# A change to a kernel

A Trainium2 kernel in raw Bass. Each change is traced through the code before it is run; then its result is given, and at the end why.

## The inputs

From the reference program:

~~~python
D_MODEL = 1024
BATCH = 1
SEQ = 256
DEPTH = 1
MEM_LEN = 256
EPS = 1e-6
HG_HEADS = 4
HG_FDIM = 128
HG_IDIM = 128
HG_WIDTH = HG_HEADS * HG_IDIM
GLA_HEADS = 4
GLA_KDIM = 64
GLA_VDIM = 128
GLA_WIDTH = GLA_HEADS * GLA_VDIM
GLA_GATE_RANK = 16
GLA_GATE_NORMALIZER = 16.0
MIX_WIDTH = HG_WIDTH + GLA_WIDTH
CHUNK = 64
IN_SPLITS = (HG_HEADS * HG_FDIM,
             HG_HEADS * HG_FDIM,
             HG_WIDTH,
             HG_WIDTH,
             GLA_HEADS * GLA_KDIM,
             GLA_HEADS * GLA_KDIM,
             GLA_WIDTH,
             GLA_WIDTH,
             GLA_GATE_RANK)
IN_WIDTH = sum(IN_SPLITS)
XA_HEADS = 4
XA_HDIM = D_MODEL // XA_HEADS
N_EXPERTS = 32
TOP_K = 4
D_EXPERT = D_MODEL
SWIGLU_LIMIT = 7.0
SWIGLU_ALPHA = 1.702
MOE_BLOCK = 256
kernel_name = "hybrid_hgrn2_gla_xattn_moe"
_drawn_inputs = setup_inputs
def setup_inputs(seed: int = 0) -> dict:
    key = jax.random.key(seed)
    ks = jax.random.split(key, 24)
    f32 = jnp.float32
    nrm = lambda k, shape, scale: jax.random.normal(k, shape, f32) * scale
    gain = lambda k, shape: 1.0 + 0.05 * jax.random.normal(k, shape, f32)
    L, D, E, F = DEPTH, D_MODEL, N_EXPERTS, D_EXPERT
    return {
        "x": nrm(ks[0], (BATCH, SEQ, D), 1.0),
        "mem": nrm(ks[1], (BATCH, MEM_LEN, D), 1.0),
        "norm_mix_w": gain(ks[2], (L, D)),
        "w_in": nrm(ks[3], (L, D, IN_WIDTH), D ** -0.5),
        "hg_lb_logits": nrm(ks[4], (L + 1, HG_HEADS * HG_FDIM), 0.1),
        "hg_onorm_w": gain(ks[5], (L, HG_IDIM)),
        "gla_w_gk2": nrm(ks[6], (L, GLA_GATE_RANK, GLA_HEADS * GLA_KDIM), GLA_GATE_RANK ** -0.5),
        "gla_b_gk": nrm(ks[7], (L, GLA_HEADS * GLA_KDIM), 0.1),
        "gla_onorm_w": gain(ks[8], (L, GLA_VDIM)),
        "w_out": nrm(ks[9], (L, MIX_WIDTH, D), MIX_WIDTH ** -0.5),
        "norm_xa_w": gain(ks[10], (L, D)),
        "norm_mem_w": gain(ks[11], (L, D)),
        "w_xq": nrm(ks[12], (L, D, D), D ** -0.5),
        "w_xkv": nrm(ks[13], (L, D, 2 * D), D ** -0.5),
        "w_xo": nrm(ks[14], (L, D, D), D ** -0.5),
        "norm_moe_w": gain(ks[15], (L, D)),
        "w_router": nrm(ks[16], (L, D, E), D ** -0.5),
        "b_router": nrm(ks[17], (L, E), 0.01),
        "w_gate_up": nrm(ks[18], (L, E, D, 2 * F), D ** -0.5),
        "b_gate_up": nrm(ks[19], (L, E, 2 * F), 0.01),
        "w_down": nrm(ks[20], (L, E, F, D), F ** -0.5),
        "b_down": nrm(ks[21], (L, E, D), 0.01),
        "norm_final_w": gain(ks[22], (D,)),
    }
def setup_inputs(seed=0):
    import zlib
    import numpy as np
    out = dict(_drawn_inputs(seed))
    spreads = {}
    factors = {'hg_lb_logits': 3.645,
     'norm_xa_w': 8.0,
     'b_gate_up': 8.0,
     'b_down': 8.0,
     'b_router': 3.085}
    for name, (base, spread) in spreads.items():
        noise = np.random.default_rng([zlib.crc32(name.encode()), seed]).standard_normal(out[name].shape)
        drawn = base * np.exp(spread * noise) if base else spread * noise
        out[name] = __import__('jax').numpy.asarray(drawn.astype(out[name].dtype))
    for name, factor in factors.items():
        out[name] = (out[name] * factor).astype(out[name].dtype)
    return out
~~~

## The kernel

This version passes the check below. Parts that the changes do not touch are left out, as marked.

~~~python
from contextlib import ExitStack
import numpy as np
import concourse.bass as bass
from concourse import mybir
F32 = mybir.dt.float32
BF16 = mybir.dt.bfloat16
I32 = mybir.dt.int32
U32 = mybir.dt.uint32
ALU = mybir.AluOpType
ACT = mybir.ActivationFunctionType
AX = mybir.AxisListType
P = 128
D = 1024
T = 256
NT = T // P
KT = D // P
# ... lines 17 to 30 left out
ROWS = 64
MAXB = T // ROWS
# ... lines 33 to 36 left out
QUARTER = D // 4
ROWS_PER = 4
WIDE = 2
DOWN_ROWS = KT // DOWN_CHUNKS
# ... lines 41 to 47 left out
SLOT = 4096
IN_PARTS = {(E - 1, CHUNKS - 2): 4, (E - 1, CHUNKS - 1): 2, (1, 2): 2, (1, 3): 3, (1, 5): 2}
PIECES = [(0, 0, D // 2), (0, D // 2, D), (1, 0, D // 2), (1, D // 2, 3 * D // 4), (1, 3 * D // 4, D)]
CUTS = 3
# ... lines 52 to 60 left out
PW = 512
SLOTS = 6
PANELS = [("w_in", C_HF, "hf1"), ("w_in", C_HQ, "hq1"), ("w_in", C_GQ, "gsD"), ("w_in", C_HI, "hiD"),
          ("w_in", C_GV, "gvD"), ("w_in", C_HG, "hgD"), ("w_in", C_GG, "ggD"), ("w_xkv", 0, "xkD"),
          ("w_xkv", PW, "xk3b"), ("w_xkv", 2 * PW, "xv01"), ("w_out", 0, "outaD"), ("w_out", PW, "outbD"),
          ("w_xkv", 3 * PW, "xv11"), ("w_xq", 0, "xqaD"), ("w_xq", PW, "xqbD"), ("w_xo", 0, "xo01"), ("w_xo", PW, "xo11")]
LEVELS = [1, 2, 4, 8, 16, 32, 64, 128]
SEVEN = ["gs", "hi", "gv", "hg", "gg", "xk", "outa", "outb", "xqa", "xqb"]
# ... lines 69 to 76 left out
JOBS = (["xT00", "xT01", "hf0", "xT10", "xT11", "hf1", "glr", "rms_row"] + four("mT") + ["z", "hq0", "hq1", "fT0", "fT1", "b0", "b1", "b2"] + five("gs")
        + five("hi") + level_jobs(1) + five("gv") + level_jobs(2) + five("hg") + level_jobs(4)
# ... lines 79 to 82 left out
        + ["sc00", "sc10", "sc01", "sc11", "xv11", "pT0", "pT1", "pT2", "pT3", "pv0", "pv1", "pv2", "pv3"]
        + ["xo00", "xo10", "eT00", "xo01", "eT01", "router0", "eT10", "xo11a", "xo11", "eT11", "router1"])
SEMS = """quarter_joined rows_summed first_product seventh_product first_kept seventh_kept t1_ready t2_ready t3_ready t4_ready w_mix_in w_mem_in pads_zeroed glr_ready hT_scaled mem_in vec_in lb_in glr_in gk_bias_in router_in moe_row_in final_row_in down_bias_in gu_bias_in
# ... lines 86 to 92 stand in the diff
 scattered seeded out_squared final_row_ready weighed final_rms out_scaled out_ready stored""".split()
def build(nc, A, out):
    ctx = ExitStack()
    with ctx:
# ... lines 97 to 99 left out
        sem = {n: ctx.enter_context(nc.semaphore(n)) for n in SEMS}
# ... lines 101 to 105 left out
        chunk_in = [ctx.enter_context(nc.semaphore(f"chunk_in{k}")) for k in range(RING)]
        last_half_in = ctx.enter_context(nc.semaphore("last_half_in"))
        last_tile_in = [ctx.enter_context(nc.semaphore(f"last_tile_in{i}")) for i in range(2)]
        banks = [ctx.enter_context(nc.psum_tensor(f"bank{b}", [P, 512], F32)) for b in range(8)]
        ring = sb("ring", RING * SLOT)
        def part(slot, first, last):
            return ring[:, slot * SLOT + first:slot * SLOT + last]
# ... lines 113 to 116 left out
        region1, region2 = part(9, 0, 2048), part(9, 2048, 4096)
        x_res_t, region10 = part(10, 0, 2048), part(10, 2048, 4096)
        region7 = sb("region7", 3 * QT * T)
# ... lines 120 to 130 left out
        x_res = tm(x_res_t)
        hT, yT, aT = fm(region1), fm(region1), fm(region1)
        oT = region1[:, :].rearrange("p (t k i) -> p t k i", t=NT, k=KT)
        memT = fm(region2)
# ... lines 135 to 150 left out
        sel = region7[:, 0:NT * ROWS // 2].bitcast(BF16).rearrange("p (t r) -> p t r", t=NT)
        one_hot = region7[:, 64:64 + ROWS // 2].bitcast(BF16)
# ... lines 153 to 156 left out
        xbT, actT = (region7[:, c:c + KT * ROWS].rearrange("p (k r) -> p k r", r=ROWS) for c in (1024, 1536))
# ... lines 158 to 169 left out
        kept = {"gs": early, "hi": early, "gv": early, "hg": early, "gg": early, "xk": middle, "xqa": later, "xqb": later,
# ... lines 171 to 174 left out
            return [[rows[:, 4 * a:4 * a + 4, t * P:(t + 1) * P] for a in range(2)] for t in range(NT)]
        def blocks_of_panel(w):
# ... lines 177 to 183 stand in the diff
        R = r_t[:, :].rearrange("p (a k t) -> p a k t", a=2, t=T)
        qxT = fm(r_t)
        b_gu_raw = r_t[:, 0:2 * D]
        h2_parts = r_t[:, :].bitcast(BF16).rearrange("p (i t n) -> p i t n", i=3, t=NT)
        o_tok = r_t[:, 0:NT * D].rearrange("p (t n) -> p t n", n=D)
        S = s_t[:, :].rearrange("p (h a i) -> p h a i", h=2 * HEADS, a=3)
# ... lines 190 to 200 left out
        masks = row_t[:, 0:(len(LEVELS) - 1) * P].rearrange("p (l i) -> p l i", i=P)
        head_sum, pair_sum = (row_t[:, c:c + PAD] for c in ((len(LEVELS) - 1) * P, (len(LEVELS) - 1) * P + PAD))
# ... lines 203 to 208 stand in the diff
        hsq = stat[:, 16:32].rearrange("p (t h) -> p t h", t=NT)
        hrms = stat[:, 64:80].rearrange("p (t h) -> p t h", t=NT)
# ... lines 211 to 224 left out
        row_scales = stat[:, 16:16 + ROWS]
        all_ones = region7[:, 4480:4480 + P]
        def panel(n):
            return part(panel_slots[n % SLOTS], 0, SLOT).rearrange("p (k n) -> p k n", n=PW)
        def panel_of_job(name):
            return panel([p[2] for p in PANELS].index(name + "D"))
        def x_part(name, t, c):
            first = OUTS.index(name) * HALF + c * QUARTER
            return x_res[:, t, first:first + QUARTER]
        def into(name, t, c):
# ... lines 235 to 242 left out
            first = (0 if name in ("hi", "hg") else 512) + c * QUARTER
            return (v_tok if name in ("hi", "gv") else gates)[:, t, first:first + QUARTER]
# ... lines 245 to 268 left out
        out_tile = tm(part(1, 0, SLOT), 0)
# ... lines 270 to 276 left out
        def wait_taken(eng, job):
            n = JOBS.index(job)
            eng.wait_ge(bank_taken[n % 8], n // 8 + 1)
# ... lines 280 to 283 left out
        rank_psum, count_psum = bank_a[:, 0:NT * E], bank_d[0:E, NT * E:NT * E + 1]
# ... lines 285 to 290 left out
        def _(sp):
            def load_x(t):
                sp.dma_start(x_res[:, t, :], A["x"][0, t * P:(t + 1) * P, :]).then_inc(x_in[t], 16)
# ... lines 294 to 296 left out
            def panel_of(name, c0):
                src = weight[name][0, :, c0:c0 + PW]
                if name in ("w_in", "w_xkv"):
                    return src.rearrange("(p k) n -> p k n", k=KT)
                return src.rearrange("(k p) n -> p k n", p=P)
            load_x(0)
            sp.dma_start(w_mix, by_row(A["norm_mix_w"][0])).then_inc(sem["w_mix_in"], 16)
# ... lines 304 to 307 left out
            sp.dma_start(w_glr, A["w_in"][0, :, C_GLR:C_GLR + RANK].rearrange("(p k) n -> p k n", k=KT)).then_inc(sem["glr_in"], 16)
            sp.dma_start(mem_raw, A["mem"][0].rearrange("(t p) n -> p t n", p=P)).then_inc(sem["mem_in"], 16)
            sp.dma_start(w_mem, by_row(A["norm_mem_w"][0])).then_inc(sem["w_mem_in"], 16)
            sp.wait_ge(sem["pads_zeroed"], 1)
            for row in range(0, P, PAD):
                sp.dma_start(gk2[row:row + RANK, :], A["gla_w_gk2"][0]).then_inc(sem["glr_in"], 16)
            sp.dma_start(lb2, A["hg_lb_logits"].rearrange("(o a) n -> o a n", o=1).broadcast_to([P, 2, 512])).then_inc(sem["lb_in"], 16)
            sp.dma_start(gk_bias, A["gla_b_gk"].broadcast_to([P, 256])).then_inc(sem["gk_bias_in"], 16)
            for n, (name, c0, _) in enumerate(PANELS):
# ... lines 317 to 321 left out
                if n == 1:
                    sp.dma_start(w_moe, by_feature(A["norm_moe_w"][0])).then_inc(sem["vec_in"], 16)
                    sp.dma_start(w_xa, by_feature(A["norm_xa_w"][0])).then_inc(sem["vec_in"], 16)
                    sp.dma_start(onorm[:, 0:VD], A["hg_onorm_w"].broadcast_to([P, VD])).then_inc(sem["vec_in"], 16)
                    sp.dma_start(onorm[:, VD:2 * VD], A["gla_onorm_w"].broadcast_to([P, VD])).then_inc(sem["vec_in"], 16)
            def load_wide(e, k):
                rows, s = ROWS_PER * P, slot_of(e, k)
                if k < GU_CHUNKS:
                    src = A["w_gate_up"][0, e, k // 2 * rows:(k // 2 + 1) * rows, :].rearrange("(p a) n -> p (a n)", a=ROWS_PER)
                else:
                    src = A["w_down"][0, e].rearrange("(p a) n -> p (a n)", a=KT)
                sp.dma_start(part(s, 0, WIDE * SLOT), src).then_inc(chunk_in[s], 16)
            def source(e, k):
                if k < GU_CHUNKS:
                    rows, c0 = ROWS_PER * P, k % 2 * SLOT
                    src = A["w_gate_up"][0, e, k // 2 * rows:(k // 2 + 1) * rows, :].rearrange("(p a) n -> p (a n)", a=ROWS_PER)
                    return src[:, c0:c0 + SLOT]
                if e == E - 1:
                    quarters = A["w_down"][0, e].rearrange("(c u h v i) n -> c h v u (i n)", c=DOWN_CHUNKS, h=2, v=2, i=DOWN_ROWS // 2)
                    return quarters[k - GU_CHUNKS]
                return A["w_down"][0, e].rearrange("(p j a) n -> j p (a n)", j=DOWN_CHUNKS, a=DOWN_ROWS)[k - GU_CHUNKS]
            def load_cols(e, k, first, last, arrived=None):
                s = slot_of(e, k)
                sp.dma_start(part(s, first, last), source(e, k)[:, first:last]).then_inc(arrived or chunk_in[s], 16)
            def load_chunk(e, k):
                if e >= E - 2 and k == GU_CHUNKS - 1:
                    load_cols(e, k, 0, 2 * D)
                    load_cols(e, k, 2 * D, SLOT, last_tile_in[e - (E - 2)])
                elif e == E - 1 and k >= GU_CHUNKS:
                    s, halves = slot_of(e, k), source(e, k)
                    for h in range(2):
                        signal = last_half_in if (e, k) == order[-1] and h == 1 else chunk_in[s]
                        for v in range(2):
                            sp.dma_start(part(s, h * SLOT // 2, (h + 1) * SLOT // 2)[v::2, :], halves[h, v]).then_inc(signal, 16)
                else:
                    load_cols(e, k, 0, SLOT)
            wait_full(sp, "outbD")
            load_chunk(0, 0)
            wait_full(sp, "xqaD")
            load_chunk(0, 1)
            wait_full(sp, "xqbD")
# ... lines 363 to 369 stand in the diff
            load_chunk(1, 0)
            wait_full(sp, "xo10")
            load_cols(1, 3, 0, D)
            wait_full(sp, "xo01")
            load_chunk(1, 1)
            sp.wait_ge(sem["panel_half"], 1)
# ... lines 376 to 383 stand in the diff
            load_chunk(1, 4)
            sp.wait_ge(sem["table_ready"], 1)
            blocks = sp.value_load(table[0:1, 0:1], min_val=1, max_val=MAXB)
            sp.wait_ge(sem["lead_half"], blocks)
            load_cols(*order[RING], 0, SLOT // 2)
            used = sp.value_load(table[0:1, 2 * E + 1:2 * E + 2], min_val=0, max_val=CHUNKS * MAXW)
            sp.wait_ge(sem["chunk_used"], sp.snap(used + 1))
            load_cols(*order[RING], SLOT // 2, SLOT)
            for e, k in order[RING + 1:]:
# ... lines 393 to 396 left out
                sp.wait_ge(sem["chunk_used"], sp.snap(used + (kb + 1)))
# ... lines 398 to 402 left out
            sp.wait_ge(sem["chunk_used"], sp.snap(last * CHUNKS + 1))
            sp.dma_start(final_in[::32, :], A["norm_final_w"].rearrange("(o n) -> o n", o=1).broadcast_to([P // 32, D])).then_inc(sem["final_row_in"], 16)
# ... lines 405 to 415 left out
        def _(pool):
            steps = [0]
            def link(ins):
                steps[0] += 1
                ins.then_inc(sem["pool_step"], 1)
                pool.wait_ge(sem["pool_step"], steps[0])
# ... lines 422 to 458 left out
            pool.dma_start(w_router, A["w_router"][0].rearrange("(k p) n -> p k n", p=P)).then_inc(sem["router_in"], 16)
            pool.dma_start(b_router, A["b_router"].broadcast_to([P, E])).then_inc(sem["router_in"], 16)
# ... lines 461 to 466 left out
            for half in range(2):
                pool.dma_start(yb[half * ROWS:half * ROWS + E, :],
                               A["b_down"][0, :, half * 512:(half + 1) * 512]).then_inc(sem["down_bias_in"], 16)
            wait_full(pool, "sc11")
# ... lines 471 to 477 stand in the diff
            def begin(job):
                n = begun[0]
# ... lines 480 to 492 left out
            def flip(job, src, t, h):
                bk = begin(job)
                for i in range(4):
                    last = flip_tile(bk, src, t, 4 * h + i)
                end(last, job)
            def flip_tile(bk, src, t, k):
                i = k % 4
                return pe.matmul(bk[:, i * P:(i + 1) * P], src[:, t, k * P:(k + 1) * P], ident[:, :], start=(i == 0), stop=(i == 3),
                                 is_transpose=True, skip_group_check=True)
            def flip_by_row(job, src, t, h):
                bk = begin(job)
                for i in range(4):
                    last = pe.transpose(bk[:, i * P:(i + 1) * P], src[:, t, 4 * h + i::KT], ident[:, :])
# ... lines 506 to 697 left out
            def flip_a(t):
                if t == 0:
                    for name in OUTS:
                        wait_taken(pe, name + "A")
# ... lines 702 to 811 left out
            for q, job in enumerate(("xo11a", "xo11")):
                c = slice(q * QUARTER, (q + 1) * QUARTER)
                bk = begin(job)
                for k in range(KT):
                    if (q, k) == (1, KT // 2):
                        late_bank = begin("eT11")
                        wait_taken(pe, "xo11a")
                        for k_late in range(4, 6):
                            last = flip_tile(late_bank, x_res, 1, k_late)
                        last.then_inc(sem["eT_part"], 1)
                    last = pe.matmul(bk[:, 0:QUARTER], oT[:, 1, k, :], w[:, k, c], start=(k == 0), stop=(k == KT - 1))
                    if (q, k) == (1, KT // 2 - 1):
                        last.then_inc(sem["panel_half"], 1)
# ... lines 825 to 831 left out
            wait_taken(pe, "xo11")
            pe.wait_ge(sem["h2T_part"], 1)
# ... lines 834 to 862 left out
            def scatter(signal=None):
                for t in range(NT):
# ... lines 865 to 868 left out
                    if signal is not None:
                        last.then_inc(signal, 1)
# ... lines 871 to 888 left out
            pe.wait_ge(sem["chosen_ready"], 1)
# ... lines 890 to 893 left out
            pe.wait_ge(sem["chosen_ready"], NT)
            pe.matmul(rank_psum[:, E:2 * E], rank_strict, chosen[:, 1, :], start=False, stop=True)
            pe.matmul(count_psum, chosen[:, 1, :], rank_ones[:, 0:1], start=False, stop=True).then_inc(sem["rank_psum"], 1)
            keep_warm()
            pe.wait_ge(sem["sel_ready"], 1)
            pe.wait_ge(sem["cut_ready"], 3 * CUTS)
            gather(range(KT // 2))
            pe.wait_ge(sem["scaled_ready"], 1)
            scales().then_inc(sem["rs_psum"], 1)
            pe.wait_ge(sem["cut_ready"], len(PIECES) * CUTS)
# ... lines 904 to 908 left out
            pe.wait_ge(sem["rs_ready"], 1)
# ... lines 910 to 917 left out
            def expert(e, slots, counts, last_tile=None, lead=False, final=False):
                def next_rows(half):
                    pe.wait_ge(sem["sel_ready"], pe.snap(w1 + 1))
                    gather(range(half * KT // 2, (half + 1) * KT // 2))
                def scatter_and_combine():
                    pe.wait_ge(sem["yb_ready"], w1)
# ... lines 924 to 928 left out
                    pe.wait_ge(sem["selg_ready"], w1)
# ... lines 930 to 933 left out
                def flip_act(bk, half, by_quarter):
                    n = DOWN_ROWS // 2
                    for i in range(n):
                        src = act_t[:, half * QUARTER + i:(half + 1) * QUARTER:n] if by_quarter else act_t[:, half * n + i::DOWN_ROWS]
# ... lines 938 to 946 left out
                with pe.Fori(0, blocks) as c:
                    w1 = pe.snap(c + 1 if lead else first + c + 1)
                    pe.wait_ge(sem["xb_ready"], w1)
                    for k in range(GU_CHUNKS):
# ... lines 951 to 956 left out
                        for a, bk in tiles_of:
# ... lines 958 to 966 left out
                            if lead and (f, bk) == (0, 1):
                                last.then_inc(sem["lead_half"], 1)
# ... lines 969 to 971 left out
                        if lead and k == 1:
                            pe.wait_ge(sem["table_ready"], 1)
                            pe.reg_load(blocks, table[0:1, 0:1])
                            pe.wait_ge(sem["gates_ready"], 1)
                            pe.wait_ge(sem["yb_ready"], w1)
# ... lines 977 to 980 left out
                    pe.wait_ge(sem["act_ready"], w1)
                    if not final:
                        pe.wait_ge(sem["act_rest"], w1)
                    flip_act(bank_u, 0, final).then_inc(sem["actT_psum"], 1)
                    if final:
                        pe.wait_ge(sem["act_rest"], w1)
                    flip_act(bank_g, 1, final).then_inc(sem["actT_rest_psum"], 1)
                    if not final:
                        next_rows(1)
                        pe.wait_ge(sem["actT_rest"], w1)
                        pe.wait_ge(sem["scaled_ready"], pe.snap(w1 + 1))
                        scales().then_inc(sem["xb_psum"], 1)
                    pe.wait_ge(sem["comb_ready"], w1)
                    pe.wait_ge(sem["actT_ready"], w1)
                    for j in range(DOWN_CHUNKS):
# ... lines 996 to 998 left out
                        for a in range(DOWN_ROWS):
                            f = DOWN_ROWS * j + a
                            if final:
# ... lines 1002 to 1005 left out
                                if (j, a) == (DOWN_CHUNKS - 1, 0):
                                    pe.wait_ge(sem["actT_rest"], w1)
                            elif (j, a) == (0, DOWN_ROWS // 2):
                                pe.wait_ge(sem["actT_rest"], w1)
# ... lines 1010 to 1012 left out
                    if final:
                        pe.wait_ge(sem["scaled_ready"], pe.snap(w1 + 1))
                        scales().then_inc(sem["xb_psum"], 1)
                    pe.wait_ge(sem["one_hot_ready"], pe.snap(w1 + 1))
                    pe.wait_ge(sem["xb_ready"], pe.snap(w1 + 1))
# ... lines 1018 to 1033 left out
            pe.wait_ge(sem["yb_ready"], pe.snap(total + 1))
            scatter(sem["scattered"])
        @block.scalar
        def _(act):
            def fn(out_, in_, func, **kw):
                return nc.scalar.activation(out_, in_, func, **kw)
            def rows_squared(src, i, t, signal):
                fn(squares, src[:, t, :], ACT.Square, scale=ROOT, accum_out=ssq[:, i + t:i + t + 1]).then_inc(signal, 1)
                act.wait_ge(signal, t + 1)
            def take(job, dst, src=None, **kw):
                wait_full(act, job)
                src = bank_of(job)[:, :] if src is None else src
# ... lines 1046 to 1051 left out
            for t in range(NT):
                act.wait_ge(x_in[t], 16)
                rows_squared(x_res, 0, t, sem["x_squared"])
# ... lines 1055 to 1061 left out
            for t in range(NT):
                act.wait_ge(sem["mem_rms"], t + 1)
                fn(mem_raw[:, t, :], mem_raw[:, t, :], ACT.Copy, scale=rstd[:, 2 + t:3 + t]).then_inc(sem["mem_scaled"], 1)
# ... lines 1065 to 1070 left out
            fn(lb2[:, 0, :], lb2[:, 0, :], ACT.Sigmoid).then_inc(sem["lb_sigmoid"], 1)
            act.wait_ge(sem["z_abs"], 1)
            fn(ez, ez, ACT.Exp).then_inc(sem["z_exp"], 1)
            act.wait_ge(sem["z_exp"], 1)
            fn(l_z, ez, ACT.Ln, bias=1.0).then_inc(sem["z_ln"], 1)
            for t in range(NT):
                act.wait_ge(sem["f_ready"], t + 1)
                fn(g_tok[:, t, 0:512], f_tok[:, t, :], ACT.Ln).then_inc(sem["lnf_ready"], 1)
            for i in range(2):
                wait_full(act, f"hq{i}")
                fn(tmp[:, i, :], bank_of(f"hq{i}")[:, :], ACT.Sigmoid).then_inc(sem["hq_sigmoid"], 1)
            for i in range(3):
                take(f"b{i}", bT[:, 2 * i:2 * i + 2, :], tiles(f"b{i}", T), scale=1.0 if i < 2 else 1.0 / GATE_NORM)
            def keep(name, scale=1.0):
# ... lines 1085 to 1091 left out
                fn(first, bank_of(name + "A")[:, 0:T], ACT.Copy).then_inc(sem["first_kept"], 1)
                act.wait_ge(sem["seventh_product"], n)
                fn(seventh, bank_of(name + "D")[:, 0:T], ACT.Copy).then_inc(sem["seventh_kept"], 1)
                take(name + "A", into(name, 0, 0), like(name, bank_of(name + "A")), scale=scale)
            def decay(n):
                act.wait_ge(sem["r_diff"], n + 1)
                fn(R[:, n % 2], R[:, n % 2], ACT.Exp).then_inc(sem["r_exp"], 1)
            def gate_sigmoid(name, i):
# ... lines 1100 to 1102 left out
                for t in range(NT):
# ... lines 1104 to 1107 left out
                    fn(tmp[:, t, :], gates[:, t, i * 512:(i + 1) * 512], ACT.Sigmoid).then_inc(sem["gate_sigmoid"], 1)
# ... lines 1109 to 1137 left out
            taken(fn(dots[:, :, HEADS:2 * HEADS].rearrange("p t (g a) -> p t g a", a=2), sums[:, :, 0:2, 1:3], ACT.Copy), "diagT")
# ... lines 1139 to 1143 left out
            for name in OUTS:
                act.wait_ge(sem["first_product"], SEVEN.index(name) + 1)
                fn(kept_of(name)[0], bank_of(name + "A")[:, 0:T], ACT.Copy).then_inc(sem["first_kept"], 1)
            take_y(1)
            take("xk3a", xkT[:, 6, 0:P], bank_of("xk3a")[:, 0:P])
            for name in OUTS:
                wait_taken(act, name + "A")
                wait_taken(act, name + "E")
            rows_squared(x_res, 4, 0, sem["x1_squared"])
# ... lines 1153 to 1155 left out
            rows_squared(x_res, 4, 1, sem["x1_squared"])
            wait_full(act, "xk3b")
            fn(xkT[:, 6, P:T], bank_of("xk3b")[:, 0:P], ACT.Copy)
            taken(fn(xkT[:, 7, :], bank_of("xk3b")[:, T:2 * T], ACT.Copy), "xk3b")
            keep("xqa")
            keep("xqb")
            for h in range(2):
                for t in range(NT):
                    job = f"sc{t}{h}"
                    act.wait_ge(sem["neg_max"], 2 * h + t + 1)
                    for i in range(2):
                        a = 2 * h + i
                        ins = fn(probs[:, t, a, :], bank_of(job)[:, i * T:(i + 1) * T], ACT.Exp, scale=rstd[:, 4 + t:5 + t],
                                 bias=nmax[:, t, a:a + 1], accum_out=psums[:, t, a:a + 1])
                    taken(ins, job)
            def bias_part(i):
# ... lines 1172 to 1176 left out
                fn(b_gu[first:P, :], b_gu_raw[first:P, :], ACT.Copy).then_inc(sem["gu_part_ready"], 1)
# ... lines 1178 to 1191 left out
            def squared(src, total, scratch):
                summed[0] += 1
                fn(scratch[:, 0:src.shape[1]], src, ACT.Square, scale=ROOT, accum_out=total).then_inc(sem["x2_squared"], 1)
                act.wait_ge(sem["x2_squared"], summed[0])
            def half_squared(t, h):
                wait_taken(act, f"xo{h}{t}")
                squared(x_res[:, t, h * HALF:(h + 1) * HALF], sq_half[:, t, h:h + 1], half_squares)
            def gate_exps(t):
                act.wait_ge(sem["gate_max"], t + 1)
                fn(gate_ex[:, t, :], logits[:, t, :], ACT.Exp, bias=ngmax[:, t:t + 1]).then_inc(sem["gate_exps"], 1)
# ... lines 1202 to 1211 stand in the diff
            half_squared(0, 0)
            act.wait_ge(sem["gu_part_ready"], 3)
            for i in range(CUTS):
                cut(0, i)
            half_squared(0, 1)
            for i in range(CUTS):
# ... lines 1218 to 1221 left out
            gate_exps(0)
            cut(2, 2)
            seed(0, 0, "xo01")
            seed(0, 1, "eT01")
            wait_taken(act, "router0")
            wait_taken(act, "xo11a")
            squared(x_res[:, 1, HALF:HALF + QUARTER], sq_quarter[:, 0:1], bank_u)
            cut(3, 0)
            act.wait_ge(sem["eT_part"], 1)
            fn(h2T[:, 4:6, :], tiles("eT11", P)[:, 0:2, :], ACT.Copy).then_inc(sem["h2T_part"], 1)
# ... lines 1232 to 1234 left out
            wait_taken(act, "xo11")
            squared(x_res[:, 1, HALF + QUARTER:D], sq_quarter[:, 1:2], bank_u)
            wait_full(act, "eT11")
            taken(fn(h2T[:, 6:8, :], tiles("eT11", P)[:, 2:4, :], ACT.Copy), "eT11")
            cut(4, 0)
            seed(1, 1, "eT11")
            gate_exps(1)
# ... lines 1242 to 1245 left out
            fn(combT, bank_d[:, 0:T], ACT.Copy).then_inc(sem["gT_ready"], 1)
# ... lines 1247 to 1249 left out
            with act.Fori(0, total) as w:
                w1 = act.snap(w + 1)
                act.wait_ge(sem["g_clamped"], w1)
                fn(bank_g[:, :], g_t, ACT.Sigmoid, scale=ALPHA).then_inc(sem["sig_ready"], 1)
                act.wait_ge(sem["comb_psum"], w1)
                fn(combT, bank_d[:, 0:T], ACT.Copy).then_inc(sem["comb_ready"], 1)
                turned = actT.rearrange("p (h i) r -> p i h r", h=2)
                act.wait_ge(sem["actT_psum"], w1)
                fn(turned[:, 0:DOWN_ROWS // 2], bank_u[:, 0:QUARTER].rearrange("p (i h r) -> p i h r", h=2, r=ROWS),
                   ACT.Copy).then_inc(sem["actT_ready"], 1)
                act.wait_ge(sem["actT_rest_psum"], w1)
                fn(turned[:, DOWN_ROWS // 2:DOWN_ROWS], bank_g[:, 0:QUARTER].rearrange("p (i h r) -> p i h r", h=2, r=ROWS),
                   ACT.Copy).then_inc(sem["actT_rest"], 1)
                act.wait_ge(sem["chunk_used"], act.snap(CHUNKS * w1))
                fn(yb, bank_d[:, :], ACT.Copy).then_inc(sem["yb_ready"], 1)
            def out_squares(t, h):
                n = 2 * t + h
                fn(r_t[:, n * 512:(n + 1) * 512], bank_y[t][h][:, :], ACT.Square, scale=ROOT,
# ... lines 1268 to 1277 left out
            for h in range(2):
                c = slice(h * 512, (h + 1) * 512)
                fn(out_tile[:, 0, c], out_tile[:, 0, c], ACT.Copy, scale=rstd[:, 0:1]).then_inc(sem["out_scaled"], 1)
# ... lines 1281 to 1283 left out
        def _(dve):
            v = nc.vector
            steps = [0]
            def link(ins):
                steps[0] += 1
                ins.then_inc(sem["dve_step"], 1)
                dve.wait_ge(sem["dve_step"], steps[0])
# ... lines 1291 to 1318 left out
            def norm_diag(t, i, squared, diag, signal):
                link(row_rms(t, i, squared))
                v.tensor_scalar(diag[:, t, :], ident[:, :], rstd[:, i + t:i + t + 1], None, ALU.mult).then_inc(signal, 1)
# ... lines 1322 to 1347 left out
            for h in range(2):
                rows = hT[:, 4 * h:4 * h + 4, :]
                v.tensor_tensor(rows, rows, rms_row.unsqueeze(1).broadcast_to([P, 4, T]), ALU.mult).then_inc(sem["hT_scaled"], 1)
# ... lines 1351 to 1427 left out
            def take_scores(n):
# ... lines 1429 to 1434 left out
                for half in range(2):
                    job = f"lv{s}_g{half}"
                    wait_full(dve, job)
                    src = bank_of(job)[:, :].rearrange("p (h t i) -> p h t i", h=2, t=NT)
# ... lines 1439 to 1457 left out
            def combine_last(name):
                n = SEVEN.index(name) + 1
                (b11, b12), (b21, b22) = blocks_of_panel(panel_of_job(name))
                wait_full(dve, name + "A")
# ... lines 1462 to 1479 left out
                taken(v.tensor_tensor(into(name, 1, 0), like(name, from_bank("D")), like(name, both), ALU.add), name + "D")
# ... lines 1481 to 1573 left out
            for name, n, b in outs:
                wait_full(dve, name + "A")
# ... lines 1576 to 1579 left out
                v.tensor_tensor(dst, dst, bank_of(name + "D")[:, 0:T], ALU.add).then_inc(sem["seventh_kept"], 1)
# ... lines 1581 to 1621 left out
            for h in range(2):
                for t in range(NT):
# ... lines 1624 to 1627 left out
                    v.tensor_tensor(p2, p2, r.unsqueeze(2).broadcast_to([P, 2, T]), ALU.mult).then_inc(sem["p_ready"], 1)
# ... lines 1629 to 1634 left out
            def choose(t):
# ... lines 1636 to 1643 left out
                v.tensor_scalar(chosen[:, t, :], left[:, t, :], -NO_LOGIT / 2, None, ALU.is_le).then_inc(sem["chosen_ready"], 1)
                v.tensor_scalar(ngmax[:, t:t + 1], top8[:, t, 0:1], -1.0, None, ALU.mult).then_inc(sem["gate_max"], 1)
            def gate_weights(t):
                dve.wait_ge(sem["gate_exps"], t + 1)
                dve.wait_ge(sem["chosen_ready"], t + 1)
# ... lines 1649 to 1652 left out
                return v.tensor_copy(selg[:, t, :].rearrange("p (h r) -> p h r", h=2)[:, :, 0:E],
                                     gate_tok[:, t, :].unsqueeze(1).broadcast_to([P, 2, E]))
# ... lines 1655 to 1658 left out
            def select_scaled(e, rows):
                for t in range(NT):
                    ins = v.tensor_scalar(scaled_sel[:, t, :], rows, rank_m[:, t, e], rstd[:, 6 + t:7 + t], ALU.is_equal, ALU.mult)
                ins.then_inc(sem["scaled_ready"], 1)
            def bias_row(e):
                v.tensor_copy(one_hot, ident3[:, e].broadcast_to([P, ROWS])).then_inc(sem["one_hot_ready"], 1)
            def select_gates(e, rows):
                for t in range(NT):
                    both = selg[:, t, :].rearrange("p (h r) -> p h r", h=2)
# ... lines 1668 to 1685 stand in the diff
                dve.wait_ge(sem["gate_done"], w1)
                v.tensor_scalar(g_t, bank_g[:, :], LIMIT, None, ALU.min).then_inc(sem["g_clamped"], 1)
                dve.wait_ge(sem["chunk_used"], dve.snap(w * CHUNKS + GU_CHUNKS))
                v.tensor_scalar(u_t, bank_u[:, :], LIMIT, -LIMIT, ALU.min, ALU.max).then_inc(sem["u_clamped"], 1)
                dve.wait_ge(sem["g_clamped"], w1)
                dve.wait_ge(sem["u_clamped"], w1)
                v.scalar_tensor_tensor(u_t, u_t, 1.0, g_t, ALU.add, ALU.mult).then_inc(sem["up_gated"], 1)
                dve.wait_ge(sem["up_gated"], w1)
                dve.wait_ge(sem["sig_ready"], w1)
# ... lines 1695 to 1701 left out
            e0, rows0 = slice(0, 1), iota[:, 0:ROWS]
            dve.wait_ge(sem["router_in"], 32)
            dve.wait_ge(sem["iota_ready"], 1)
# ... lines 1705 to 1720 stand in the diff
            link(v.scalar_tensor_tensor(mean, sq_half[:, 0, 0:1], EPS, sq_half[:, 0, 1:2], ALU.add, ALU.add))
            newton_steps(rstd[:, 6:7], mean).then_inc(sem["x2_rms"], 1)
            rest(1, 0)
            take_e(0, 1)
            rest(1, 1)
# ... lines 1726 to 1732 stand in the diff
            rest(2, 1)
            def add_quarter(job, piece):
                t, first, last = PIECES[piece]
                wait_full(dve, job)
# ... lines 1737 to 1751 stand in the diff
            newton_steps(rstd[:, 7:8], mean).then_inc(sem["x2_rms"], 1)
            dve.wait_ge(sem["x2_rms"], 2)
            choose(1)
            rest(4, 0)
            dve.wait_ge(sem["chosen_ready"], NT)
            dve.wait_ge(sem["rank_psum"], 1)
            ranks = rank_psum.rearrange("p (t e) -> p t e", e=E)
# ... lines 1759 to 1762 left out
            link(v.tensor_scalar(nb_col, count_psum, float(ROWS), 1.0, ALU.is_gt, ALU.add))
            for m in range(2, MAXB):
                ins = v.scalar_tensor_tensor(nb_col, count_psum, float(m * ROWS), nb_col, ALU.is_gt, ALU.add)
                if m < MAXB - 1:
                    link(ins)
            ins.then_inc(sem["nb_ready"], 1)
# ... lines 1769 to 1776 stand in the diff
            v.tensor_copy(table_f[0:1, 0:2 * E], rows_psum)
            link(v.tensor_scalar(table_f[0:1, 2 * E:3 * E], rows_psum[:, E:2 * E], float(CHUNKS), -float(CHUNKS), ALU.mult, ALU.add))
            v.tensor_copy(table[0:1, 0:2 * E], table_f[0:1, 0:2 * E])
            v.tensor_scalar(table[0:1, 2 * E:3 * E], table_f[0:1, 2 * E:3 * E], 0.0, None, ALU.max)
            v.scalar_tensor_tensor(table[0:1, 3 * E + 1:3 * E + 2], table_f[0:1, E - 1:E], -1.0, table_f[0:1, 2 * E - 1:2 * E],
                                   ALU.add, ALU.add)
            v.tensor_tensor(table[0:1, 3 * E:3 * E + 1], table_f[0:1, E - 1:E], table_f[0:1, 2 * E - 1:2 * E],
                            ALU.add).then_inc(sem["table_ready"], 1)
            scale_xb(KT // 2, KT, sem["xb_rest"])
            v.tensor_scalar(spans, iota[0:E, 0:MAXW], first_col, None, ALU.is_gt)
            link(v.tensor_tensor(end_col, first_col, nb_col, ALU.add))
            link(v.tensor_scalar(ended, iota[0:E, 0:MAXW], end_col, None, ALU.is_gt))
            v.tensor_tensor(spans, spans, ended, ALU.subtract).then_inc(sem["spans_ready"], 1)
# ... lines 1790 to 1792 left out
            v.tensor_scalar(blocks_of[0:1, MAXW:2 * MAXW], ended[0:1, :], -1.0, float(ROWS), ALU.add,
# ... lines 1794 to 1799 left out
            with dve.Fori(0, last) as w:
                w1 = dve.snap(w + 1)
                e_of = dve.value_load(blocks_of[0:1, bass.ds(w1, 1)], min_val=0, max_val=E - 1)
                row_of = dve.value_load(blocks_of[0:1, bass.ds(w1 + MAXW, 1)], min_val=0, max_val=T - ROWS)
                e, rows = bass.ds(e_of, 1), iota[:, bass.ds(row_of, ROWS)]
                select(e, rows)
                select_scaled(e, rows)
                activate(w)
                bias_row(e)
                dve.wait_ge(sem["comb_psum"], w1)
                select_gates(e, rows)
# ... lines 1811 to 1816 stand in the diff
            v.memset(stat[:, 2:3], 0.0).then_inc(sem["one_hot_ready"], 1)
            v.memset(stat[:, 3:4], 0.0).then_inc(sem["xb_ready"], 1)
            activate(last)
# ... lines 1820 to 1839 left out
_INS = ["x", "mem", "norm_mix_w", "w_in", "hg_lb_logits", "hg_onorm_w", "gla_w_gk2", "gla_b_gk", "gla_onorm_w", "w_out",
        "norm_xa_w", "norm_mem_w", "w_xq", "w_xkv", "w_xo", "norm_moe_w", "w_router", "b_router", "w_gate_up",
# ... lines 1842 to 1855 left out
~~~

## The check

Each version is built for the chip and then run in the instruction-level simulator with its race detector on. The run must end, and the outputs must be finite and agree with the reference within bounds. A version can fail by a data race, a semaphore race, a deadlock, NaN or inf, wrong values, a read of memory that it has not written, or a refusal by the build. The simulator fills memory that was never written with NaN and refuses most reads of bytes that still belong to an earlier tile.

## Change 1, to the kernel above

~~~diff
--- before.py
+++ after.py
@@ -86,7 +86,7 @@
  consts_ready sums_ready ident_ready masks_ready rank_consts s_zeroed x_squared x_diag mem_squared mem_rms mem_scaled lb_diff lb_sigmoid f_ready lnf_ready
  z_abs z_exp z_ln g_ready hq_sigmoid r_diff r_exp r_ready gate_sigmoid gate_ready y_ready x1_squared
  neg_max p_ready x2_squared x2_rms gu_part_ready gu_rest_ready router_scaled
- eT_part lead_half rank_psum h2T_part xw_ready cut_ready rest_ready panel_half scaled_ready rs_psum rs_ready gate_max gate_exps chosen_ready gates_ready up_gated
+ eT_part lead_half rank_psum h2T_part cut_ready rest_ready panel_half scaled_ready rs_psum rs_ready gate_max gate_exps chosen_ready gates_ready up_gated
  nb_ready table_psum table_ready gT_psum gT_ready xb_rest
  dve_step pool_step iota_ready sel_ready one_hot_ready xb_psum xb_ready comb_psum comb_ready gate_done
  g_clamped u_clamped sig_ready act_ready act_rest selg_ready chunk_used actT_psum actT_ready actT_rest_psum actT_rest yb_ready spans_ready blocks_psum blocks_ready
@@ -177,7 +177,6 @@
             return [[w[:, 4 * a:4 * a + 4, c * QUARTER:(c + 1) * QUARTER] for c in range(2)] for a in range(2)]
         xn = tm(region10)
         left_over = region10[:, 0:D]
-        norm_row = region2[:, 0:D]
         h2T = region10[:, D:2 * D].rearrange("p (k t) -> p k t", t=P)
         squares = r_t[:, 2 * D:3 * D]
         half_squares = r_t[:, 2 * D + HALF:3 * D]
@@ -203,6 +202,7 @@
         dots_raw = late[:, 640:640 + T]
         rank_strict, rank_ones = region7[:, 512:640], region7[:, 640:768]
         w_mix, w_xa, w_mem, w_moe = (cols[:, i * KT:(i + 1) * KT] for i in range(4))
+        w_gathered = w_mix
         rstd = sb("rstd", 8)
         scaled_sel = sb("scaled_sel", NT * ROWS)[:, :].rearrange("p (t r) -> p t r", t=NT)
         ssq = stat[:, 8:16]
@@ -363,7 +363,7 @@
             load_chunk(0, 2)
             wait_full(sp, "xv11")
             load_chunk(0, 3)
-            load_cols(1, 3, 3 * D, SLOT)
+            load_cols(1, 3, 2 * D, SLOT)
             wait_full(sp, "pv3")
             load_chunk(0, 4)
             load_chunk(0, 5)
@@ -376,8 +376,7 @@
             load_cols(1, 2, 0, SLOT // 2)
             wait_full(sp, "xo11")
             load_cols(1, 2, SLOT // 2, SLOT)
-            sp.wait_ge(sem["xw_ready"], len(PIECES))
-            load_cols(1, 3, D, 3 * D)
+            load_cols(1, 3, D, 2 * D)
             wait_full(sp, "router1")
             sp.wait_ge(sem["seeded"], 2 * NT)
             sp.wait_ge(sem["cut_ready"], CUTS * len(PIECES))
@@ -471,7 +470,8 @@
             for first in range(0, P, E):
                 pool.dma_start(b_gu_raw[first:first + E, :], A["b_gate_up"][0]).then_inc(sem["gu_bias_in"], 16)
             wait_full(pool, "xv11")
-            pool.dma_start(norm_row, A["norm_moe_w"].broadcast_to([P, D])).then_inc(sem["moe_row_in"], 16)
+            by_gathered_row = A["norm_moe_w"][0].rearrange("(c p a) -> p c a", p=P, a=ROWS_PER)
+            pool.dma_start(w_gathered.rearrange("p (c a) -> p c a", a=ROWS_PER), by_gathered_row).then_inc(sem["moe_row_in"], 16)
         @block.tensor
         def _(pe):
             begun, done = [0], [0]
@@ -1202,10 +1202,12 @@
             def cut(piece, i):
                 t, first, last = PIECES[piece]
                 if i == 0:
-                    act.wait_ge(sem["xw_ready"], piece + 1)
+                    wait_taken(act, ("xo00", "xo10", "xo01", "xo11a", "xo11")[piece])
+                    src = x_res[:, t, first:last]
                 else:
                     act.wait_ge(sem["rest_ready"], (CUTS - 1) * piece + i)
-                fn(h2_parts[:, i, t, first:last], left_over[:, first:last], ACT.Copy).then_inc(sem["cut_ready"], 1)
+                    src = left_over[:, first:last]
+                fn(h2_parts[:, i, t, first:last], src, ACT.Copy).then_inc(sem["cut_ready"], 1)
             def seed(t, half, job):
                 wait_taken(act, job)
                 fn(bank_y[t][half][:, :], x_res[:, t, half * 512:(half + 1) * 512], ACT.Copy).then_inc(sem["seeded"], 1)
@@ -1668,18 +1670,17 @@
                     ins = v.tensor_scalar(both, rows.unsqueeze(1).broadcast_to([P, 2, ROWS]), rank_m[:, t, e], gate_tok[:, t, e],
                                           ALU.is_equal, ALU.mult)
                 ins.then_inc(sem["selg_ready"], 1)
+            def scales_by_weight(lo, hi):
+                of_features = w_gathered[:, lo:hi].unsqueeze(2).broadcast_to([P, hi - lo, ROWS])
+                link(v.tensor_tensor(xbT[:, lo:hi, :], of_features, row_scales.unsqueeze(1).broadcast_to([P, hi - lo, ROWS]), ALU.mult))
             def scale_xb(lo, hi, signal):
                 src = bank_a[:, lo * ROWS:hi * ROWS].rearrange("p (k r) -> p k r", r=ROWS)
-                v.tensor_tensor(xbT[:, lo:hi, :], src, row_scales.unsqueeze(1).broadcast_to([P, hi - lo, ROWS]),
-                                ALU.mult).then_inc(signal, 1)
-            def weigh_rows(piece):
-                t, first, last = PIECES[piece]
-                v.tensor_tensor(left_over[:, first:last], x_res[:, t, first:last], norm_row[:, first:last],
-                                ALU.mult).then_inc(sem["xw_ready"], 1)
+                v.tensor_tensor(xbT[:, lo:hi, :], src, xbT[:, lo:hi, :], ALU.mult).then_inc(signal, 1)
             def rest(piece, i):
                 t, first, last = PIECES[piece]
                 dve.wait_ge(sem["cut_ready"], CUTS * piece + i + 1)
-                v.tensor_tensor(left_over[:, first:last], left_over[:, first:last], h2_parts[:, i, t, first:last],
+                src = x_res[:, t, first:last] if i == 0 else left_over[:, first:last]
+                v.tensor_tensor(left_over[:, first:last], src, h2_parts[:, i, t, first:last],
                                 ALU.subtract).then_inc(sem["rest_ready"], 1)
             def activate(w):
                 w1 = dve.snap(w + 1)
@@ -1705,16 +1706,13 @@
             v.tensor_tensor(w_router, w_router, w_moe.unsqueeze(2).broadcast_to([P, KT, E]), ALU.mult).then_inc(sem["router_scaled"], 1)
             v.memset(selg[:, :, :], 0.0)
             bias_row(e0)
-            dve.wait_ge(sem["moe_row_in"], 16)
             dve.wait_ge(sem["gu_part_ready"], 3)
             add_rows("xo", 0, 0)
             wait_taken(dve, "xo00")
-            weigh_rows(0)
             rest(0, 0)
             rest(0, 1)
             add_rows("xo", 0, 1)
             wait_taken(dve, "xo10")
-            weigh_rows(1)
             take_e(0, 0)
             dve.wait_ge(sem["x2_squared"], 2)
             mean = ssq[:, 6:7]
@@ -1726,7 +1724,6 @@
             dve.wait_ge(sem["x2_rms"], 1)
             add_rows("xo", 1, 0)
             wait_taken(dve, "xo01")
-            weigh_rows(2)
             choose(0)
             rest(2, 0)
             take_e(1, 0)
@@ -1737,15 +1734,12 @@
                 taken(v.tensor_tensor(x_res[:, t, first:last], x_res[:, t, first:last], bank_of(job)[:, 0:QUARTER], ALU.add), job)
                 wait_taken(dve, job)
             add_quarter("xo11a", 3)
-            dve.wait_ge(sem["cut_ready"], 2 * CUTS)
-            weigh_rows(3)
             gate_weights(0)
             rest(3, 0)
             dve.wait_ge(sem["x2_squared"], 4)
             v.scalar_tensor_tensor(sq_partial, sq_half[:, 1, 0:1], EPS, sq_quarter[:, 0:1], ALU.add, ALU.add)
             rest(3, 1)
             add_quarter("xo11", 4)
-            weigh_rows(4)
             dve.wait_ge(sem["x2_squared"], 5)
             mean = ssq[:, 7:8]
             link(v.tensor_tensor(mean, sq_partial, sq_quarter[:, 1:2], ALU.add))
@@ -1769,8 +1763,11 @@
             dve.wait_ge(sem["rs_psum"], 1)
             v.tensor_copy(row_scales, bank_g[:, 0:ROWS]).then_inc(sem["rs_ready"], 1)
             dve.wait_ge(sem["rs_ready"], 1)
+            dve.wait_ge(sem["moe_row_in"], 16)
+            scales_by_weight(0, KT // 2)
             dve.wait_ge(sem["xb_psum"], 1)
             scale_xb(0, KT // 2, sem["xb_ready"])
+            scales_by_weight(KT // 2, KT)
             gate_weights(1).then_inc(sem["gates_ready"], 1)
             dve.wait_ge(sem["table_psum"], 1)
             v.tensor_copy(first_col, first_psum)
@@ -1811,6 +1808,7 @@
                 dve.wait_ge(sem["xb_psum"], dve.snap(w1 + 1))
                 v.tensor_copy(row_scales, bank_g[:, 0:ROWS]).then_inc(sem["rs_ready"], 1)
                 dve.wait_ge(sem["rs_ready"], dve.snap(w1 + 1))
+                scales_by_weight(0, KT)
                 scale_xb(0, KT, sem["xb_ready"])
             v.memset(stat[:, 0:1], 0.0).then_inc(sem["sel_ready"], 1)
             v.memset(stat[:, 1:2], 0.0).then_inc(sem["scaled_ready"], 1)
~~~

### Trace

1. The diff, hunk by hunk.
 - `SEMS`: `xw_ready` is removed.
 - `norm_row = region2[:, 0:D]` is removed.
 - `w_gathered = w_mix` is added, an alias of 8 columns of `cols`.
 - SP: the early part of chunk (1, 3) grows from `3 * D..SLOT` to `2 * D..SLOT`.
 - SP: the late part shrinks to `D..2 * D` and loses its `xw_ready` wait.
 - Pool: the norm weight goes to `w_gathered` as `[128, 2, 4]`, still with 16 on `moe_row_in`.
 - ACT `cut`: i == 0 waits for a taken bank and reads `x_res`.
 - DVE: `scales_by_weight` is added and contains a `link`; `scale_xb` now multiplies PSUM by `xbT` in place; `weigh_rows` goes; `rest(.., 0)` reads `x_res`.
 - DVE lead: `moe_row_in` and `cut_ready` waits and `weigh_rows` calls go; later `moe_row_in` is waited for and two `scales_by_weight` calls are added.
 - DVE `Fori` body: `scales_by_weight(0, KT)` comes before `scale_xb(0, KT, ...)`.

2. Is anything left that names `xw_ready` or `norm_row`? Every printed use (SP, `cut`, `weigh_rows`, Pool) is edited away, and no printed line uses either afterwards.

3. Does the earlier load of chunk (1, 3) overwrite live bytes? The rings of regions show `region1, region2 = part(9, 0, 2048), part(9, 2048, 4096)`. Six chunks per expert (four gate-up, two down) put (1, 3) at index 9, assuming the plain order; the definition of `slot_of` is left out. Columns 2048..4096 are then `memT`. The load follows SP's `wait_full(sp, "xv11")`, the same event after which the old code wrote `norm_row` over the first 1024 of those columns. `xv11` is the last job in the list that takes memory through `w_xkv`, so its completion covers the `memT` products, which run in order on TensorE.

4. Is the `D..2 * D` load safe without `xw_ready`? Those columns are `oT[:, 1]`, read by `xo01`, `xo11a` and `xo11`. `wait_full(sp, "xo11")` stands just above and closes it. The part count agrees with `(1, 3): 3`: `2 * D..SLOT`, `0..D`, `D..2 * D`.

5. The Pool DMA: 1024 weights as `(c p a)` with p = 128 and a = 4 give c = 2, so the source is `[128, 2, 4]`, and `w_mix` viewed `(c a)` is the same shape. Partition is dim 0 on the SBUF side, so it is legal. Feature = 512c + 4p + a matches `w_gate_up` rows `k // 2 * 512` rearranged `(p a)`. The body of `gather` is left out, but its operand has to match that row order for the weights, with k = 4c + a. Could the mixer's reader of `w_mix` still be running? That reader is in left-out lines; it serves the mixer norm, whose products precede `xv11` by dozens of jobs. Nothing printed contradicts that order.

6. ACT `cut` with i == 0. Pieces 0 to 4 wait for `xo00`, `xo10`, `xo01`, `xo11a`, `xo11`. Piece 0 is t 0, first half, added by `add_rows("xo", 0, 0)`, followed by `wait_taken(dve, "xo00")`; piece 2 is t 1, first half, and `xo01`; pieces 3 and 4 are the two quarters, whose `taken(...)` write is on `x_res` directly. The names agree with `f"xo{h}{t}"`, so each read follows its write.

7. `left_over` is shared by columns: pieces 0 and 2 both use 0..512. Can `rest(2, 0)` write it while `cut(0, 2)` reads it? It waits `cut_ready >= 3 * 2 + 0 + 1 = 7`, which needs all six cuts of pieces 0 and 1. `rest(3, 0)` waits for 10, covering piece 1 on columns 512..768. `rest(4, 0)` waits for 13. The deleted `cut_ready >= 2 * CUTS` wait is subsumed. `rest(0, 1)` reads what `rest(0, 0)` wrote: `cut_ready >= 2` needs `cut(0, 1)`, which needs `rest_ready >= 1`. Closed.

8. The lead block. `row_scales` is copied and `rs_ready >= 1` awaited; `moe_row_in >= 16` covers `w_gathered`. `scales_by_weight(0, 4)` writes `xbT[:, 0:4]`, and its `link` waits for its own increment of `dve_step`. Then `xb_psum` and `scale_xb`: one PSUM input and one SBUF input, which is legal. The second half repeats this: `link` in straight-line code, then `scale_xb(KT // 2, KT, ...)`. Each static `link` has its own number, so both reads are ordered.

9. The loop. The added call runs inside `with dve.Fori(0, last) as w:`. The body of `link` is
 `steps[0] += 1`, `ins.then_inc(sem["dve_step"], 1)`, `dve.wait_ge(sem["dve_step"], steps[0])`.
 `steps` is a Python list advanced once while the body is traced, not per trip. Call the number after that call N. Does the wait hold on every trip?
 - Trip w = 0: `dve_step` stands at N - 1 (each earlier link added one), the product raises it to N, the wait for N holds the engine properly.
 - Trip w = 1: `dve_step` is already N. The product is issued, and the wait for the constant N passes at once, whether or not the product has finished.
 - A middle trip w = 15: the value is N + 14 or more before the product; the wait passes at once.
 - Last trip: the same.
 The other waits of the loop use `dve.snap(w1 + 1)` or `w1`, so they count trips; this one does not.

10. What follows the empty wait? `scale_xb(0, KT, sem["xb_ready"])` reads `xbT[:, 0:8, :]`, all 512 columns just being written, and writes the same bytes. No other wait stands between the two. Does VectorE's queue order close it? The Trainium skill's VectorE page says the DRAIN does not make a same-engine read-after-write safe, and that without a semaphore the tail of a tile just written was read stale. Strict queue issue is therefore no cover, and the kernel itself links dependent VectorE operations elsewhere. So the read of `xbT`, and its overwrite, are unordered with the preceding write from trip 1 on.

11. How many trips run? `blocks` has `min_val=1`, and the count column starts from `ALU.is_gt, ALU.add` with 1.0, so each of 32 experts has at least one block; `last` is near 31 or higher, depending on left-out lines. Trip 1 is certain.

12. Is this a semaphore race instead? All increments of `dve_step` come from the one VectorE queue and the wait's threshold was met in trip 0; the wait is stale rather than met by competing increments. The harm lands on `xbT` bytes. Any `link` after the loop, in left-out lines, would also wait for too small a number, but later.

13. Weighing. Hunks for SP, Pool, ACT and the lead block hold on what is printed. The certain fault is the constant-threshold `link` inside the dynamic loop, met on its second trip: `scale_xb` touches `xbT` with nothing ordering it after `scales_by_weight`. No deadlock precedes it, since the wait is only too weak. The forecast is a data race, with a semaphore complaint on `dve_step` the less likely alternative.

Verdict before the run: it fails with a data race (chance of passing: 5 in 100).

### Result

The version failed with a data race.

~~~text
RaceCondition: Single-core race (core 0)
READ(region7) without proper synchronization with prior op WRITE(region7) which is DVE instruction #459, but this READ is only synchronized with DVE instructions through #458.
Prior Instruction I-6195 : DVE TensorTensor wait:S[rs_ready]>=R[DVE_tmp_6190] out=[dt.float32@region7_set+1024:[[4608, 128], [1, 512]]] in=[dt.float32@norm_cols_set:[[32, 128], [1, 8], [0, 64]], dt.float32@stat_set+16:[[104, 128], [0, 8], [1, 64]]] op=AluOpType.mult  update:S[dve_step]++1
Current Instruction I-6197 : DVE TensorTensor wait:S[dve_step]>=127 out=[dt.float32@region7_set+1024:[[4608, 128], [1, 512]]] in=[dt.float32@bank0_set:[[512, 128], [1, 512]], dt.float32@region7_set+1024:[[4608, 128], [1, 512]]] op=AluOpType.mult  update:S[xb_ready]++1
Prior Instruction Traceback:
  File 
~~~

## Why change 1 failed

Another version passed the same check. Against the failing version:

~~~diff
--- before.py
+++ after.py
@@ -1672,7 +1672,8 @@
                 ins.then_inc(sem["selg_ready"], 1)
             def scales_by_weight(lo, hi):
                 of_features = w_gathered[:, lo:hi].unsqueeze(2).broadcast_to([P, hi - lo, ROWS])
-                link(v.tensor_tensor(xbT[:, lo:hi, :], of_features, row_scales.unsqueeze(1).broadcast_to([P, hi - lo, ROWS]), ALU.mult))
+                v.tensor_tensor(xbT[:, lo:hi, :], of_features, row_scales.unsqueeze(1).broadcast_to([P, hi - lo, ROWS]),
+                                ALU.mult).then_inc(sem["rs_ready"], 1)
             def scale_xb(lo, hi, signal):
                 src = bank_a[:, lo * ROWS:hi * ROWS].rearrange("p (k r) -> p k r", r=ROWS)
                 v.tensor_tensor(xbT[:, lo:hi, :], src, xbT[:, lo:hi, :], ALU.mult).then_inc(signal, 1)
@@ -1765,6 +1766,7 @@
             dve.wait_ge(sem["rs_ready"], 1)
             dve.wait_ge(sem["moe_row_in"], 16)
             scales_by_weight(0, KT // 2)
+            dve.wait_ge(sem["rs_ready"], 2)
             dve.wait_ge(sem["xb_psum"], 1)
             scale_xb(0, KT // 2, sem["xb_ready"])
             scales_by_weight(KT // 2, KT)
@@ -1779,6 +1781,7 @@
                                    ALU.add, ALU.add)
             v.tensor_tensor(table[0:1, 3 * E:3 * E + 1], table_f[0:1, E - 1:E], table_f[0:1, 2 * E - 1:2 * E],
                             ALU.add).then_inc(sem["table_ready"], 1)
+            dve.wait_ge(sem["rs_ready"], 3)
             scale_xb(KT // 2, KT, sem["xb_rest"])
             v.tensor_scalar(spans, iota[0:E, 0:MAXW], first_col, None, ALU.is_gt)
             link(v.tensor_tensor(end_col, first_col, nb_col, ALU.add))
@@ -1807,8 +1810,9 @@
                 select_gates(e, rows)
                 dve.wait_ge(sem["xb_psum"], dve.snap(w1 + 1))
                 v.tensor_copy(row_scales, bank_g[:, 0:ROWS]).then_inc(sem["rs_ready"], 1)
-                dve.wait_ge(sem["rs_ready"], dve.snap(w1 + 1))
+                dve.wait_ge(sem["rs_ready"], dve.snap(2 * w + 4))
                 scales_by_weight(0, KT)
+                dve.wait_ge(sem["rs_ready"], dve.snap(2 * w + 5))
                 scale_xb(0, KT, sem["xb_ready"])
             v.memset(stat[:, 0:1], 0.0).then_inc(sem["sel_ready"], 1)
             v.memset(stat[:, 1:2], 0.0).then_inc(sem["scaled_ready"], 1)
~~~

`scales_by_weight` ends in `link`, whose body does `steps[0] += 1` and `dve.wait_ge(sem["dve_step"], steps[0])`. `steps` is a Python list advanced while the kernel is traced, and the call stands once inside `with dve.Fori(0, last) as w:`, so every trip waits for the same constant. The message prints it: I-6197 has `wait:S[dve_step]>=127`, while I-6195 does `update:S[dve_step]++1`.

On trip 0 the product raises the count to 127 and the wait holds. From trip 1 the count is already 127 or more, so nothing orders `scale_xb`'s read of `xbT` (region7+1024, 512 columns) after the product's write. Instruction #458, which the message counts as synchronized, is likely the `row_scales` copy covered by `rs_ready`.

The repair counts the product on `rs_ready`. The lead takes 1, 2 and 3; each trip adds two, so the copy is `2 * w + 4` and the product `2 * w + 5`. This is a real cure.

The deciding rule, that a wait in a loop for work which every trip does anew must grow with the trips when its semaphore is only ever raised, comes from the code and the message. The VectorE page says the DRAIN does not make a same-engine read-after-write safe, but its stale cases are other accesses, so harm from this full-tile pair is unmeasured.

The trace in hindsight. Step 9 decided it, with step 10: a trace-time constant in `link`, empty from trip 1, and no other wait before `scale_xb`. The printed threshold makes its N equal to 127.

One step has a false detail. Step 9 says "The other waits of the loop use `dve.snap(w1 + 1)` or `w1`"; `activate(w)` also waits for `dve.snap(w * CHUNKS + GU_CHUNKS)`. That too grows with the trip, so the finding stands.

Steps 3, 5 and 7 rested partly on left-out lines: `slot_of`, the bodies of `gather` and the `w_mix` reader, and some `cut` calls. The passing version keeps those changed lines, which settles them for the simulator only. The result also settles step 12: the complaint was about the bytes, not `dve_step`.

To carry over. When a helper that waits on a Python-side counter is called inside a `Fori` body, check that its threshold grows with the loop variable; on a semaphore that only rises, as `dve_step` does here, a constant holds only on the first trip. When the increments move to another semaphore, recount every wait on it, as with `2 * w + 4` and `2 * w + 5` here.
